# A change to a kernel

A Trainium2 kernel in Tile for eight cores. Each change is traced through the code before it is run; then its result is given, and at the end why.

## The inputs

From the reference program:

~~~python
D_MODEL = 2048
BATCH = 1
SEQ = 256
DEPTH = 1
PLE_DIM = 256
HGRN_HEADS = 8
HGRN_HEAD_DIM = 128
HGRN_WIDTH = HGRN_HEADS * HGRN_HEAD_DIM
HGRN_CHUNK = 64
MOBA_HEADS = 8
MOBA_HEAD_DIM = 128
MOBA_WIDTH = MOBA_HEADS * MOBA_HEAD_DIM
MOBA_BLOCK = 256
MOBA_TOPK = 3
MOBA_QBLOCK = 64
ROPE_THETA = 10000.0
N_GROUPS = 4
EXPERTS_PER_GROUP = 8
N_EXPERTS = N_GROUPS * EXPERTS_PER_GROUP
TOPK_IN_GROUP = 2
D_EXPERT = 512
MOE_ROW_BLOCK = 128
IN_COLS = 4 * HGRN_WIDTH + 3 * MOBA_WIDTH + 2 * D_MODEL
EPS = 1e-6
NEG_INF = -1e30
kernel_name = "hybrid_hgrn2_moba_hmoe_block"
_drawn_inputs = setup_float32
def setup_float32(seed: int = 0) -> dict:
    key = jax.random.key(0)
    ks = jax.random.split(key, 20)
    f32 = jnp.float32
    nrm = lambda k, shape, s: jax.random.normal(k, shape, f32) * s
    gain = lambda k, shape: 1.0 + 0.02 * jax.random.normal(k, shape, f32)
    return {
        "x": nrm(ks[0], (BATCH, SEQ, D_MODEL), 1.0),
        "p": nrm(ks[1], (DEPTH, BATCH, SEQ, PLE_DIM), 1.0),
        "norm_mix_g": gain(ks[2], (DEPTH, D_MODEL)),
        "w_in": nrm(ks[3], (DEPTH, D_MODEL, IN_COLS), D_MODEL ** -0.5),
        "hgrn_lb_raw": nrm(ks[4], (DEPTH + 1, HGRN_WIDTH), 0.5),
        "hgrn_norm_g": gain(ks[5], (DEPTH, HGRN_HEAD_DIM)),
        "w_up_hgrn": nrm(ks[6], (DEPTH, HGRN_WIDTH, D_MODEL), HGRN_WIDTH ** -0.5),
        "w_up_moba": nrm(ks[7], (DEPTH, MOBA_WIDTH, D_MODEL), MOBA_WIDTH ** -0.5),
        "w_out": nrm(ks[8], (DEPTH, D_MODEL, D_MODEL), D_MODEL ** -0.5),
        "norm_ffn_g": gain(ks[9], (DEPTH, D_MODEL)),
        "w_router_group": nrm(ks[10], (DEPTH, D_MODEL, N_GROUPS), D_MODEL ** -0.5),
        "w_router_expert": nrm(ks[11], (DEPTH, D_MODEL, N_EXPERTS), D_MODEL ** -0.5),
        "w_exp_gate": nrm(ks[12], (DEPTH, N_EXPERTS, D_MODEL, D_EXPERT), D_MODEL ** -0.5),
        "w_exp_up": nrm(ks[13], (DEPTH, N_EXPERTS, D_MODEL, D_EXPERT), D_MODEL ** -0.5),
        "w_exp_down": nrm(ks[14], (DEPTH, N_EXPERTS, D_EXPERT, D_MODEL), D_EXPERT ** -0.5),
        "norm_ple_g": gain(ks[15], (DEPTH, D_MODEL)),
        "w_ple_gate": nrm(ks[16], (DEPTH, D_MODEL, D_MODEL), D_MODEL ** -0.5),
        "w_ple_proj": nrm(ks[17], (DEPTH, PLE_DIM, D_MODEL), PLE_DIM ** -0.5),
        "norm_final_g": gain(ks[18], (D_MODEL,)),
    }
def setup_float32(seed=0):
    import zlib
    import numpy as np
    out = dict(_drawn_inputs(seed))
    spreads = {}
    factors = {'hgrn_norm_g': 3.319, 'norm_ple_g': 49.601, 'norm_final_g': 8.09, 'norm_ffn_g': 2.817}
    for name, (base, spread) in spreads.items():
        noise = np.random.default_rng([zlib.crc32(name.encode()), seed]).standard_normal(out[name].shape)
        drawn = base * np.exp(spread * noise) if base else spread * noise
        out[name] = __import__('jax').numpy.asarray(drawn.astype(out[name].dtype))
    for name, factor in factors.items():
        out[name] = (out[name] * factor).astype(out[name].dtype)
    return out
def setup_inputs():
    return {k: jnp.asarray(v).astype(jnp.bfloat16) for k, v in setup_float32(0).items()}
~~~

## The kernel

This version passes the check below. Parts that the changes do not touch are left out, as marked.

~~~python
import numpy as np
import ml_dtypes
from contextlib import ExitStack
import concourse.bass as bass
import concourse.tile as tile
from concourse import mybir
from concourse.libnrt import PhysicalAddress, get_dma_mask_from_physical, logical_to_physical_core_id
BF = mybir.dt.bfloat16
H16 = mybir.dt.float16
F32 = mybir.dt.float32
U8 = mybir.dt.uint8
I32 = mybir.dt.int32
A = mybir.ActivationFunctionType
O = mybir.AluOpType
AX = mybir.AxisListType
ET = mybir.EngineType
ALL8 = ("core_a", "core_b", "hbm")
GROUPS = [list(range(8))]
EPS = 1e-6
D = 2048
STEP = 32
NLE = "natural_log_exp_and_others"
EXPSET = "exp_and_others"
def input_shard_spec():
    return {
        "hgrn_lb_raw": (None, ALL8),
        "w_up_hgrn": (None, None, ALL8),
        "w_up_moba": (None, None, ALL8),
        "w_out": (None, None, ALL8),
        "norm_ffn_g": (None, ALL8),
        "w_router_group": (None, ALL8, None),
        "w_router_expert": (None, ALL8, None),
        "w_exp_gate": (None, ALL8, None, None),
        "w_exp_up": (None, ALL8, None, None),
        "w_exp_down": (None, ALL8, None, None),
        "norm_ple_g": (None, ALL8),
        "w_ple_gate": (None, None, ALL8),
        "w_ple_proj": (None, None, ALL8),
        "norm_final_g": (ALL8,),
    }
def _constants():
    p = np.arange(128)
    inv = (10000.0 ** (-np.arange(64, dtype=np.float32) / np.float32(64))).astype(np.float32)
    ang = np.arange(256, dtype=np.float32)[None, :] * inv[:, None]
    trig = np.concatenate([np.concatenate([np.cos(ang)] * 2, 0), np.concatenate([np.sin(ang)] * 2, 0)], 1)
    rot = np.zeros((128, 128))
    rot[p[:64] + 64, p[:64]] = -1.0
    rot[p[64:] - 64, p[64:]] = 1.0
    tri = (p[:, None] < p[None, :]).astype(np.float32)
    iota = np.tile(np.arange(32)[None, :], (128, 1))
    ehot = (p[:, None] // 32 == np.arange(4)[None, :]).astype(np.float32)
    b = np.concatenate([np.eye(128), tri, rot, iota, ehot, p[:, None] % 32], 1).astype(np.float32)
    m = [(p[:, None] == p[None, :])]
    for l in range(7):
        h = 1 << l
        s, t = p[:, None], p[None, :]
        m.append((s // (2 * h) == t // (2 * h)) & (s % (2 * h) < h) & (t % (2 * h) >= h))
    return trig.astype(np.float16), b.astype(ml_dtypes.bfloat16), np.concatenate(m, 1).astype(np.uint8)
def kernel(tc, ins, outs):
    nc = tc.nc
    trig, cb, cm = _constants()
    trig_d = nc.inline_tensor(trig, name="cst_trig")
    cb_d = nc.inline_tensor(cb, name="cst_bf16")
    cm_d = nc.inline_tensor(cm, name="cst_u8")
    pid = nc.partition_id()
    V, S, G, T, SP = nc.vector, nc.scalar, nc.gpsimd, nc.tensor, nc.sync
    w_in = ins["w_in"][0]
    with ExitStack() as ctx:
        ctx.enter_context(nc.allow_non_contiguous_dma("small parameter loads"))
        wp = ctx.enter_context(tc.sbuf_pool(name="wp", bufs=27))
        mp = ctx.enter_context(tc.sbuf_pool(name="mp", bufs=1))
        pp = ctx.enter_context(tc.psum_pool(name="pp", bufs=8))
        def ps(shape, dt=F32):
            return pp.tile(shape, dt, name="ps", tag="ps")
        def sb(name, shape, dt=F32, tag=None, bufs=None):
            if tag is None:
                return mp.tile(shape, dt, name=name)
            return mp.tile(shape, dt, name=name, tag=tag, bufs=bufs or 1)
        def tmp(name, shape=(128, 256), dt=F32):
            return mp.tile(list(shape), dt, name=name, tag="t1", bufs=8)
        def big(name, tag, dt, pat, **kw):
            n = 4160 if dt in (BF, H16) else 2080
            t = mp.tile([128, n], dt, name=name, tag=tag)
            return t[:, 0:n - n // 65].rearrange(pat, **kw)
        dmas = []
        def wload(srcs, shape, sub=None, into=None, grain=512):
            t = wp.tile([128] + shape, BF, name="w", tag="w") if into is None else into
            dsts = [t[:]] if sub is None else sub(t)
            for d_, s_ in zip(dsts, srcs):
                n_ = d_.shape[1]
                m_ = max(1, n_ * d_.shape[2] // grain)
                for h_ in range(m_):
                    r_ = slice(h_ * n_ // m_, (h_ + 1) * n_ // m_)
                    i_ = SP.dma_start(out=d_[:, r_], in_=s_[:, r_])
                    ahead = 6 if grain == 512 else 4
                    if len(dmas) >= ahead:
                        tc.add_manual_dep(
                            i_.ins, dmas[-ahead].ins.name,
                            mybir.DependencyInfo(mybir.DependencyClass.Sync, mybir.DependencyReason.DATA),
                            reason="pace the weight stream",
                        )
                    dmas.append(i_)
            return t
        def allgather(stream, send, recv, pat="R p f -> S p R f"):
            with tc.collective(replica_groups=GROUPS, shared_outs=[recv], sems=1, stream=stream) as cc:
                (r,) = cc.sems
                inc = cc.remote_dma_broadcast_einops(recv, send, remote_sem=r, repeat=pat)
                cc.wait_inc(r, inc, acquire=[recv])
        def to_rank0(stream, send, recv, a):
            with tc.collective(replica_groups=GROUPS, shared_outs=[recv[:, a]], sems=1, stream=stream) as cc:
                (r,) = cc.sems
                for arm in tc.SwitchCoreId([ET.Pool], n=256):
                    rank = arm.logical % 8
                    to = logical_to_physical_core_id(arm.logical - rank, arm.node_id_4, trn_type="TRN2")
                    pa, mask = PhysicalAddress.from_phys(to), get_dma_mask_from_physical(arm.pa.phys, to)
                    cc.remote_dma(recv[:, a, rank, :], send, remote_sem=r, pid=pa.pnc, routing_id=pa.rid, dma_engine_mask=mask)
                    if rank == 0:
                        n = 0
# ... lines 119 to 121 left out
                        cc.wait_inc(r, n, acquire=[recv[:, a]])
        def swap(stream, send, recv):
            with tc.collective(replica_groups=GROUPS, shared_outs=[recv], sems=1, stream=stream) as cc:
                (r,) = cc.sems
                for arm in tc.SwitchCoreId([ET.Pool], n=256):
                    rank = arm.logical % 8
                    to = logical_to_physical_core_id(arm.logical - rank + (rank ^ 1), arm.node_id_4, trn_type="TRN2")
                    pa, mask = PhysicalAddress.from_phys(to), get_dma_mask_from_physical(arm.pa.phys, to)
                    cc.remote_dma(recv, send, remote_sem=r, pid=pa.pnc, routing_id=pa.rid, dma_engine_mask=mask)
                    back = get_dma_mask_from_physical(to, arm.pa.phys)
                    cc.wait_inc(r, bin(back).count("1"), acquire=[recv])
        def kp(ap):
            return ap.rearrange("(k p) c -> p k c", p=128)
        def head_cols(base):
            return kp(w_in[:, bass.ds(pid * 128 + base, 128)])
        ctx.enter_context(tc.manual_schedule(engines={ET.PE, ET.Activation, ET.DVE, ET.SP}))
        cstb = sb("cstb", [128, 421], BF)
        S.dma_start(out=cstb[:], in_=cb_d[:, :])
        x_sb = big("x_sb", "B0", BF, "p (a d) -> p a d", a=2)
        xs = ins["x"][0].rearrange("(a p) d -> p a d", p=128)
        for a in range(2):
            SP.dma_start(out=x_sb[:, a, :], in_=xs[:, a, :])
        rows = sb("rows", [19, 128], BF)
        S.dma_start(out=rows[0:16, :], in_=ins["norm_mix_g"][0].rearrange("(k p) -> k p", p=128))
        SP.dma_start(out=rows[16:17, :], in_=ins["hgrn_norm_g"][:, :])
        SP.dma_start(out=rows[17:19, :], in_=ins["hgrn_lb_raw"][:, :])
        identb, trib, rotb = cstb[:, 0:128], cstb[:, 128:256], cstb[:, 256:384]
        iotab, ehot = cstb[:, 384:416], cstb[:, 416:420]
        own_, oth_, pair_ = pid % 2, (pid + 1) % 2, (pid // 2) * 256
        def pair_cols(base):
            return [wload([kp(w_in[kk * 1024:(kk + 1) * 1024, bass.ds(pair_ + base, 256)])], [8, 256], grain=1024) for kk in range(2)]
        w_fq = pair_cols(oth_ * 1024)
        w_vg = pair_cols(own_ * 1024 + 2048)
        cstm = sb("cstm", [128, 8, 128], U8)
        SP.dma_start(out=cstm[:], in_=cm_d[:, :].rearrange("p (l c) -> p l c", l=8))
        w_kq = pair_cols(oth_ * 1024 + 4096)
        trigf = sb("trigf", [128, 512], H16)
        SP.dma_start(out=trigf[:], in_=trig_d[:, :])
        w_mv = wload([head_cols(6144)], [16, 128], grain=1024)
        w_g = {}
        for nm, base in (("a", 7168), ("b", 9216)):
            for kk in range(2):
                w_g[nm, kk] = wload([kp(w_in[kk * 1024:(kk + 1) * 1024, bass.ds(pid * 256 + base, 256)])], [8, 256], grain=1024)
        w_uh = wload([kp(ins["w_up_hgrn"][0])], [8, 256])
        w_um = wload([kp(ins["w_up_moba"][0])], [8, 256])
        w_o = [wload([kp(ins["w_out"][0, kk * 1024:(kk + 1) * 1024, :])], [8, 256]) for kk in range(2)]
        gfin_b = sb("gfin_b", [128, 256], BF)
        wr_b = sb("wr_b", [128, 2, 36], BF)
        epsb = sb("epsb", [128, 1])
        V.memset(epsb[:], EPS)
        onesf = sb("onesf", [128, 256])
        G.memset(onesf[:], 1.0)
        onesb = sb("onesb", [128, 128], BF)
        G.memset(onesb[:], 1.0)
        identf = sb("identf", [128, 128])
        G.tensor_copy(out=identf[:], in_=identb)
        identh = sb("identh", [128, 128], H16)
        G.tensor_copy(out=identh[:], in_=identb)
        causal = sb("causal", [128, 128])
        G.tensor_scalar(out=causal[:], in0=trib, scalar1=-1e30, scalar2=None, op0=O.mult)
        acc = sb("acc", [128, 2, 128])
        G.memset(acc[:], 0.0)
        S.preload_act_table_set(NLE)
        ss0 = sb("ss0", [128, 2])
        jk = [sb("jk%d" % a, [128, D], BF, tag="B%d" % (4 + a)) for a in range(2)]
        S.activation(out=jk[0][:], in_=x_sb[:, 0, :], func=A.Square, accum_out=ss0[:, 0:1])
        pr = ps([128, 19], BF)
        T.transpose(pr[:], rows[:], identb[0:19, 0:19])
        par = sb("par", [128, 19])
        V.tensor_copy(out=par[:], in_=pr[:])
        g_mix, g_hn, lbr = par[:, 0:16], par[:, 16:17], par[:, 17:19]
        V.scalar_tensor_tensor(out=jk[1][:], in0=x_sb[:, 1, :], scalar=1.0, in1=x_sb[:, 1, :], op0=O.mult, op1=O.mult,
                               accum_out=ss0[:, 1:2])
        xh = big("xh", "B1", H16, "p (k t) -> p k t", k=16)
        xl = big("xl", "B2", H16, "p (k t) -> p k t", k=16)
        pts = []
        for k4 in range(4):
            pt = ps([128, 4, 256], BF)
            pts.append(pt)
            for k in range(4):
                for a in range(2):
                    T.transpose(pt[:, k, a * 128:(a + 1) * 128],
                                x_sb[:, a, (k4 * 4 + k) * 128:(k4 * 4 + k + 1) * 128], identb)
        rs = sb("rs", [128, 2])
        dg = tmp("dg", (128, 2, 128))
        th = sb("th", [128, 1])
        V.tensor_sub(out=th[:], in0=lbr[:, 0:1], in1=lbr[:, 1:2])
        V.tensor_scalar(out=th[:], in0=th[:], scalar1=-80.0, scalar2=None, op0=O.max)
        for k4 in range(4):
            for k in range(4):
                kt = k4 * 4 + k
                S.activation(out=xh[:, kt, :], in_=pts[k4][:, k, :], func=A.Copy, scale=g_mix[:, kt:kt + 1])
            if k4 == 0:
                S.activation(out=rs[:], in_=ss0[:], func=A.Ln, scale=1.0 / D, bias=epsb[:, 0:1])
                S.activation(out=rs[:], in_=rs[:], func=A.Exp, scale=-0.5)
                S.activation(out=th[:], in_=th[:], func=A.Exp, scale=-1.0)
            for k in range(4):
                kt = k4 * 4 + k
                V.scalar_tensor_tensor(out=xl[:, kt, :], in0=pts[k4][:, k, :], scalar=g_mix[:, kt:kt + 1],
                                       in1=xh[:, kt, :], op0=O.mult, op1=O.subtract)
            if k4 == 0:
                for a in range(2):
                    V.tensor_scalar(out=dg[:, a, :], in0=identf[:], scalar1=rs[:, a:a + 1], scalar2=None, op0=O.mult)
        rows2 = sb("rows2", [4, 128], BF)
        S.dma_start(out=rows2[0:2, :], in_=ins["norm_ple_g"][0].rearrange("(k p) -> k p", p=128))
        S.dma_start(out=rows2[2:4, :], in_=ins["norm_ffn_g"][0].rearrange("(k p) -> k p", p=128))
        gffn_b = sb("gffn_b", [128, 256], BF)
        grow = sb("grow", [1, 512], BF)
        S.dma_start(out=grow[:, 0:256], in_=ins["norm_ffn_g"][:, :])
        S.dma_start(out=grow[:, 256:512], in_=ins["norm_final_g"][:].rearrange("(a d) -> a d", a=1))
        S.dma_start(out=wr_b[:, :, 0:4], in_=kp(ins["w_router_group"][0]))
        S.dma_start(out=wr_b[:, :, 4:36], in_=kp(ins["w_router_expert"][0]))
        xo = sb("xo", [128, 2, 256], BF)
        G.tensor_copy(out=xo[:], in_=x_sb[:, :, bass.ds(pid * 256, 256)])
        S.preload_act_table_set(EXPSET)
        lb = sb("lb", [128, 1])
        V.tensor_scalar(out=lb[:], in0=th[:], scalar1=1.0, scalar2=None, op0=O.add)
        V.reciprocal(out=lb[:], in_=lb[:])
        hA = sb("hA", [128, 1])
        V.tensor_scalar(out=hA[:], in0=lb[:], scalar1=-0.5, scalar2=0.5, op0=O.mult, op1=O.add)
        hB = sb("hB", [128, 1])
        V.tensor_scalar(out=hB[:], in0=lb[:], scalar1=0.5, scalar2=0.5, op0=O.mult, op1=O.add)
        gn = sb("gn", [128, 1])
        V.tensor_scalar(out=gn[:], in0=g_hn, scalar1=0.5, scalar2=None, op0=O.mult)
        def projT(w, two):
            p_ = ps([128, 256])
            for kt in range(16):
                T.matmul(p_[:], lhsT=w(kt), rhs=xh[:, kt, :], start=kt == 0, stop=kt == 15 and not two)
                if two:
                    T.matmul(p_[:], lhsT=w(kt), rhs=xl[:, kt, :], start=False, stop=kt == 15)
            return p_
        def pair_proj(w, two, blocks=(0, 1), p_=None, mid=None):
            p_ = ps([128, 512]) if p_ is None else p_
            for kt in range(16):
                for b in blocks:
                    w_ = w[kt // 8][:, kt % 8, b * 128:(b + 1) * 128]
                    o_, first, last = p_[:, b * 256:(b + 1) * 256], kt == 0 and b == blocks[0], kt == 15 and b == blocks[-1]
                    T.matmul(o_, lhsT=w_, rhs=xh[:, kt, :], start=first, stop=last and not two)
                    if two:
                        T.matmul(o_, lhsT=w_, rhs=xl[:, kt, :], start=False, stop=last)
                if kt == 7 and mid is not None:
                    mid()
            return p_
        prb = ps([128, 256])
        p_fq = pair_proj(w_fq, False, mid=lambda: T.matmul(prb[:], lhsT=onesf[:, 0:128], rhs=dg[:].rearrange("p a t -> p (a t)"),
                                                           start=True, stop=True))
        rsB = sb("rsB", [128, 256])
        V.tensor_copy(out=rsB[:], in_=prb[:])
        cosR = sb("cosR", [128, 256], tag="cosR")
        sinR = sb("sinR", [128, 256])
        G.tensor_mul(out=cosR[:], in0=trigf[:, 0:256], in1=rsB[:])
        G.tensor_mul(out=sinR[:], in0=trigf[:, 256:512], in1=rsB[:])
        def flat(t):
            return t[:].rearrange("p k t -> p (k t)")
        def mine(t):
            return flat(t)[:, bass.ds(own_ * 256, 256)]
        def theirs(t):
            return flat(t)[:, bass.ds(oth_ * 256, 256)]
        def share(stream, p_, both, recv):
            z = tmp("z_" + stream)
            V.tensor_mul(out=z[:], in0=p_[:, bass.ds(oth_ * 256, 256)], in1=rsB[:])
            swap(stream, z[:], recv[:])
            V.tensor_mul(out=mine(both), in0=p_[:, bass.ds(own_ * 256, 256)], in1=rsB[:])
        z_fq = sb("z_fq", [128, 2, 256], tag="Ta")
        r_fq = sb("r_fq", [128, 256], tag="sndM0")
        share("fq", p_fq, z_fq, r_fq)
        def gate_z(p_, name):
            z = tmp(name)
            V.tensor_mul(out=z[:], in0=p_[:], in1=rsB[:])
            return z
        def tanh_half(z, name, out=None):
            t_ = tmp(name) if out is None else out
            S.activation(out=t_[:] if out is None else out, in_=z, func=A.Tanh, scale=0.5)
            return t_
        t_fq = sb("t_fq", [128, 2, 256], tag="x1")
        S.activation(out=mine(t_fq), in_=mine(z_fq), func=A.Tanh, scale=0.5)
        S.activation(out=theirs(t_fq), in_=r_fq[:], func=A.Tanh, scale=0.5)
        V.tensor_copy(out=theirs(z_fq), in_=r_fq[:])
        zq = z_fq[:, 1, :]
        fg = tmp("fg")
        V.tensor_scalar(out=fg[:], in0=t_fq[:, 0, :], scalar1=hA[:, 0:1], scalar2=hB[:, 0:1], op0=O.mult, op1=O.add)
        V.tensor_scalar(out=fg[:], in0=fg[:], scalar1=1e-19, scalar2=None, op0=O.max)
        kk_ = sb("kk", [128, 256], tag="kk")
        V.tensor_scalar(out=kk_[:], in0=fg[:], scalar1=-1.0, scalar2=1.0, op0=O.mult, op1=O.add)
        kk16 = sb("kk16", [128, 256], H16)
        G.tensor_copy(out=kk16[:], in_=kk_[:])
        q2 = sb("q2", [128, 256], tag="q2")
        V.scalar_tensor_tensor(out=q2[:], in0=t_fq[:, 1, :], scalar=1.0, in1=zq, op0=O.add, op1=O.mult)
        q16 = sb("q16", [128, 256], H16)
        G.tensor_copy(out=q16[:], in_=q2[:])
        S.preload_act_table_set(NLE)
        lf = tmp("lf")
        S.activation(out=lf[:], in_=fg[:], func=A.Ln)
        bb = sb("bb", [128, 256], tag="bb")
        V.tensor_tensor_scan(out=bb[:], data0=onesf[:], data1=lf[:], initial=0.0, op0=O.mult, op1=O.add)
        p_vg = pair_proj(w_vg, True)
        z_vg = sb("z_vg", [128, 2, 256], tag="Tb")
        dd = big("dd", "B0", F32, "p (l t) -> p l t", l=8)
        qd = sb("qd", [128, 8, 256], H16, tag="B5")
        kd = sb("kd", [128, 8, 256], H16, tag="B4")
        r_vg = sb("r_vg", [128, 256], tag="sndM1")
        share("vg", p_vg, z_vg, r_vg)
        for l in range(8):
            h = 1 << l
            nb = 256 // (2 * h)
            b3 = bb[:].rearrange("p (n s h) -> p n s h", s=2, h=h)
            d3 = dd[:, l, :].rearrange("p (n s h) -> p n s h", s=2, h=h)
            ref = b3[:, :, 0, h - 1:h].to_broadcast([128, nb, h])
            V.tensor_sub(out=d3[:, :, 0, :], in0=ref, in1=b3[:, :, 0, :])
            V.tensor_sub(out=d3[:, :, 1, :], in0=b3[:, :, 1, :], in1=ref)
            S.activation(out=dd[:, l, :], in_=dd[:, l, :], func=A.Exp)
            G.tensor_mul(out=kd[:, l, :], in0=dd[:, l, :], in1=kk_[:])
            if l in (4, 7):
                ls = slice(0, 4) if l == 4 else slice(4, 8)
                V.tensor_mul(out=qd[:, ls, :], in0=dd[:, ls, :], in1=q2[:].unsqueeze(1).to_broadcast([128, 4, 256]))
        def level(l):
            p_s = ps([128, 2, 128])
            for i in range(2):
                sl = slice(i * 128, (i + 1) * 128)
                if l < 0:
                    T.matmul(p_s[:, i, :], lhsT=kk16[:, sl], rhs=q16[:, sl], start=True, stop=True)
                else:
                    T.matmul(p_s[:, i, :], lhsT=kd[:, l, sl], rhs=qd[:, l, sl], start=True, stop=True)
            V.copy_predicated(out=acc[:], mask=cstm[:, l + 1:l + 2, :].to_broadcast([128, 2, 128]), data=p_s[:])
        def gate_proj(nm, j, two):
            return projT(lambda kt: w_g[nm, kt // 8][:, kt % 8, j * 128:(j + 1) * 128], two)
        p_kq = pair_proj(w_kq, False, (0,))
        level(-1)
        pair_proj(w_kq, False, (1,), p_kq)
        kr = sb("kr", [128, 512], H16)
        for b in range(2):
            S.activation(out=kr[:, b * 256:(b + 1) * 256], in_=p_kq[:, b * 256:(b + 1) * 256], func=A.Copy)
        p_mv = ps([128, 2, 128])
        for a in range(2):
            for kt in range(16):
                T.matmul(p_mv[:, a, :], lhsT=xh[:, kt, a * 128:(a + 1) * 128], rhs=w_mv[:, kt, :], start=kt == 0, stop=kt == 15)
        vm = sb("vm", [128, 2, 128], H16)
        for a in range(2):
            S.activation(out=vm[:, a, :], in_=p_mv[:, a, :], func=A.Copy, scale=rs[:, a:a + 1])
        gt = {"b": sb("gate_b", [128, 2, 256], tag="Ta")}
        p_gb0 = gate_proj("b", 0, False)
        p_r = ps([128, 512])
        T.matmul(p_r[:], lhsT=rotb, rhs=kr[:], start=True, stop=True)
        kq = sb("kq", [128, 2, 256], H16)
        skq = sb("skq", [128, 256], H16)
        def rope(who, out):
            ra, rb = tmp("ra"), tmp("rb")
            V.tensor_mul(out=ra[:], in0=p_kq[:, bass.ds(who * 256, 256)], in1=cosR[:])
            V.tensor_mul(out=rb[:], in0=p_r[:, bass.ds(who * 256, 256)], in1=sinR[:])
            V.tensor_add(out=out, in0=ra[:], in1=rb[:])
        rope(oth_, skq[:])
        r_kq = sb("r_kq", [128, 256], H16, tag="jk2")
        swap("kq", skq[:], r_kq[:])
        for l in range(0, 4):
            level(l)
        V.tensor_copy(out=theirs(z_vg), in_=r_vg[:])
        V.tensor_mul(out=gt["b"][:, 0, :], in0=p_gb0[:], in1=rsB[:])
        p_vh = ps([128, 2, 128])
        for a in range(2):
            T.transpose(p_vh[:, a, :], z_vg[:, 0, a * 128:(a + 1) * 128], identf[:])
        vh = sb("vh", [128, 2, 128], tag="vh")
        S.activation(out=vh[:], in_=p_vh[:], func=A.Copy)
        zog = z_vg[:, 1, :]
        og3 = sb("og3", [128, 256])
        V.tensor_scalar(out=og3[:], in0=zog, scalar1=-80.0, scalar2=None, op0=O.max)
        S.activation(out=og3[:], in_=og3[:], func=A.Exp, scale=-1.0)
        S.activation(out=og3[:], in_=og3[:], func=A.Ln, bias=onesf[:, 0:1])
        S.activation(out=og3[:], in_=og3[:], func=A.Exp, scale=-1.0)
        p_gb1 = gate_proj("b", 1, False)
        p_s7 = ps([128, 128])
        for l in range(4, 7):
            level(l)
        T.matmul(p_s7[:], lhsT=kd[:, 7, 0:128], rhs=qd[:, 7, 128:256], start=True, stop=True)
        V.scalar_tensor_tensor(out=og3[:], in0=og3[:], scalar=gn[:, 0:1], in1=zog, op0=O.mult, op1=O.mult)
        sc01 = sb("sc01", [128, 128])
        S.activation(out=sc01[:], in_=p_s7[:], func=A.Copy)
        rope(own_, mine(kq))
        V.tensor_copy(out=theirs(kq), in_=r_kq[:])
        p_o = ps([128, 256])
        T.matmul(p_o[:, 0:128], lhsT=vh[:, 0, :], rhs=acc[:, 0, :], start=True, stop=True)
        T.matmul(p_o[:, 128:256], lhsT=vh[:, 0, :], rhs=sc01[:], start=True, stop=False)
        T.matmul(p_o[:, 128:256], lhsT=vh[:, 1, :], rhs=acc[:, 1, :], start=False, stop=True)
        osq = tmp("osq")
        S.activation(out=osq[:], in_=p_o[:], func=A.Square)
        V.tensor_mul(out=gt["b"][:, 1, :], in0=p_gb1[:], in1=rsB[:])
        p_m = ps([128, 256])
        T.matmul(p_m[:], lhsT=onesf[:, 0:128], rhs=osq[:], start=True, stop=True)
        rso = tmp("rso")
        S.activation(out=rso[:], in_=p_m[:], func=A.Ln, scale=0.25 / 128.0, bias=epsb[:, 0:1])
        S.activation(out=rso[:], in_=rso[:], func=A.Exp, scale=-0.5)
        S.preload_act_table_set(EXPSET)
        V.tensor_mul(out=rso[:], in0=rso[:], in1=og3[:])
        oh = tmp("oh")
        V.tensor_mul(out=oh[:], in0=p_o[:], in1=rso[:])
        def hilo(send, src):
            V.tensor_copy(out=send[:, 0:256], in_=src)
            V.tensor_sub(out=send[:, 256:512], in0=src, in1=send[:, 0:256])
        sndH = sb("sndH", [128, 512], H16)
        evH = big("evH", "B3", H16, "p (r f) -> p r f", r=8)
        hilo(sndH, oh[:])
        allgather("e1h", sndH[:], evH)
        scale = 128.0 ** -0.5
        P_ = [sb("P0", [128, 128], H16), sb("P1", [128, 256], H16)]
        p_sc = []
        for a in range(2):
            n = 128 * (a + 1)
            p_s = ps([128, n])
            T.matmul(p_s[:], lhsT=kq[:, 1, a * 128:(a + 1) * 128], rhs=kq[:, 0, 0:n], start=True, stop=True)
            p_sc.append(p_s)
        p_ga0 = gate_proj("a", 0, True)
        for a in range(2):
            n = 128 * (a + 1)
            p_s = p_sc[a]
            sm = tmp("sm%d" % a)
            if a == 1:
                S.activation(out=sm[:, 0:128], in_=p_s[:, 0:128], func=A.Copy)
            V.tensor_add(out=sm[:, n - 128:n], in0=p_s[:, n - 128:n], in1=causal[:])
            mx = sb("mx%d" % a, [128, 1])
            V.reduce_max(out=mx[:], in_=sm[:, 0:n], axis=AX.X)
            V.tensor_scalar(out=mx[:], in0=mx[:], scalar1=-scale, scalar2=None, op0=O.mult)
            sumv = sb("sum%d" % a, [128, 1])
            S.activation(out=sm[:, 0:n], in_=sm[:, 0:n], func=A.Exp, scale=scale, bias=mx[:, 0:1], accum_out=sumv[:])
            V.reciprocal(out=sumv[:], in_=sumv[:])
            V.tensor_scalar(out=P_[a][:], in0=sm[:, 0:n], scalar1=sumv[:, 0:1], scalar2=None, op0=O.mult)
        S.activation(out=gt["b"][:], in_=gt["b"][:], func=A.Tanh, scale=0.5)
        gt["a"] = sb("gate_a", [128, 2, 256], tag="Tb")
        tanh_half(gate_z(p_ga0, "gz")[:], "", out=gt["a"][:, 0, :])
        p_t = ps([128, 3, 128], H16)
        T.transpose(p_t[:, 0, :], P_[0][:], identh[:])
        T.transpose(p_t[:, 1, :], P_[1][:, 0:128], identh[:])
        T.transpose(p_t[:, 2, :], P_[1][:, 128:256], identh[:])
        PT = sb("PT", [128, 3, 128], H16)
        V.tensor_copy(out=PT[:], in_=p_t[:])
        p_om = ps([128, 256])
        T.matmul(p_om[:, 0:128], lhsT=vm[:, 0, :], rhs=PT[:, 0, :], start=True, stop=True)
        T.matmul(p_om[:, 128:256], lhsT=vm[:, 0, :], rhs=PT[:, 1, :], start=True, stop=False)
        T.matmul(p_om[:, 128:256], lhsT=vm[:, 1, :], rhs=PT[:, 2, :], start=False, stop=True)
        sndA = sb("sndA", [128, 256], H16)
        evA = sb("evA", [128, 8, 256], H16, tag="B4")
        V.tensor_copy(out=sndA[:], in_=p_om[:])
        allgather("e1a", sndA[:], evA[:])
        def up_h(j):
            p_ = ps([128, 256])
            for r in range(8):
                for i in range(2):
                    T.matmul(p_[:], lhsT=w_uh[:, r, j * 128:(j + 1) * 128], rhs=evH[:, r, i * 256:(i + 1) * 256],
                             start=r == 0 and i == 0, stop=r == 7 and i == 1)
            return p_
        def gated(nm, j, p_):
            m_ = tmp("m" + nm)
            V.scalar_tensor_tensor(out=m_[:], in0=gt[nm][:, j, :], scalar=1.0, in1=p_[:], op0=O.add, op1=O.mult)
            return m_
        def up_m(j):
            p_ = ps([128, 256])
            for r in range(8):
                T.matmul(p_[:], lhsT=w_um[:, r, j * 128:(j + 1) * 128], rhs=evA[:, r, :], start=r == 0, stop=r == 7)
            return p_
        sndM = [sb("sndM%d" % j, [128, 512], H16, tag="sndM%d" % j) for j in range(2)]
        evM = []
        def merge(j, ma, p_):
            m_ = gated("b", j, p_)
            V.tensor_add(out=m_[:], in0=m_[:], in1=ma[:])
            hilo(sndM[j], m_[:])
            evM.append(big("evM%d" % j, "B%d" % j, H16, "p (r f) -> p r f", r=8))
            allgather("e2%d" % j, sndM[j][:], evM[j])
# ... lines 487 to 496 left out
        V.tensor_copy(out=par2[:], in_=pr2[:])
        g_ple, g_ffn = par2[:, 0:2], par2[:, 2:4]
        V.tensor_scalar(out=g_ple, in0=g_ple, scalar1=1.0 / 32.0, scalar2=None, op0=O.mult)
        p_gr = ps([128, 512])
        T.matmul(p_gr[:], lhsT=onesb[0:1, :], rhs=grow[:], start=True, stop=True)
        V.tensor_scalar(out=gfin_b[:], in0=p_gr[:, 256:512], scalar1=1.0 / 16.0, scalar2=None, op0=O.mult)
        V.tensor_copy(out=gffn_b[:], in_=p_gr[:, 0:256])
# ... lines 504 to 509 left out
        def x1_mm(j, a, rs_):
            for r in rs_:
                kt = 2 * r + j
                for i in range(2):
                    T.matmul(p_x[a][:], lhsT=evM[j][:, r, i * 256 + a * 128:i * 256 + (a + 1) * 128],
                             rhs=w_o[kt // 8][:, kt % 8, :], start=j == 0 and r == 0 and i == 0,
                             stop=j == 1 and r == 7 and i == 1)
# ... lines 517 to 521 left out
        def x1_out(a):
            V.scalar_tensor_tensor(out=x1[:, a, :], in0=p_x[a][:], scalar=0.5, in1=xo[:, a, :], op0=O.mult, op1=O.add)
            S.activation(out=jk2[:], in_=x1[:, a, :], func=A.Square, accum_out=lgs[:, a, 36:37])
            p_xt = ps([128, 2, 128])
            for j in range(2):
                T.transpose(p_xt[:, j, :], x1[:, a, j * 128:(j + 1) * 128], identf[:])
            V.tensor_copy(out=x1T[:, :, a * 128:(a + 1) * 128], in_=p_xt[:])
        def logits(a):
            for j in range(2):
                T.matmul(p_l[a][:], lhsT=x1T[:, j, a * 128:(a + 1) * 128], rhs=wr[:, j, :], start=j == 0, stop=j == 1)
            V.tensor_copy(out=lgs[:, a, 0:36], in_=p_l[a][:])
# ... lines 533 to 545 left out
        V.tensor_mul(out=x1g[:].rearrange("p (a c) -> p a c", a=2), in0=x1[:], in1=gffn_b[:].unsqueeze(1).to_broadcast([128, 2, 256]))
        lg = sb("lg", [128, 2, 40])
        V.tensor_reduce(out=lg[:].rearrange("p a f -> p (a f)"), in_=evL[:].rearrange("p r f -> p f r"), axis=AX.X, op=O.add)
        rs2 = sb("rs2", [128, 2, 1])
        S.activation(out=rs2[:], in_=lg[:, :, 36:37], func=A.Ln, scale=1.0 / D, bias=epsb[:, 0:1])
        S.activation(out=rs2[:], in_=rs2[:], func=A.Exp, scale=-0.5)
        gmx = sb("gmx", [128, 2, 1])
        V.reduce_max(out=gmx[:], in_=lg[:, :, 0:4], axis=AX.X)
        goh = sb("goh", [128, 2, 4])
        V.tensor_tensor(out=goh[:], in0=lg[:, :, 0:4], in1=gmx[:].to_broadcast([128, 2, 4]), op=O.is_equal)
        V.tensor_scalar(out=goh[:], in0=goh[:], scalar1=1e30, scalar2=-1e30, op0=O.mult, op1=O.add)
# ... lines 557 to 565 left out
        V.tensor_tensor(out=selb[:], in0=em[:], in1=m8[:, :, 1:2].to_broadcast([128, 2, 32]), op=O.is_ge)
# ... lines 567 to 571 left out
        V.tensor_scalar(out=sel[:], in0=selb[:], scalar1=-512.0, scalar2=512.0, op0=O.mult, op1=O.add)
        pos = sb("pos", [128, 2, 32], BF)
        V.tensor_add(out=pos[:], in0=sel[:], in1=p_c[:])
# ... lines 575 to 577 left out
        def choose(chosen, pos_):
            for h in range(2):
                for a in range(2):
                    es = slice(16 * h, 16 * h + 16)
                    V.tensor_tensor(out=chosen[:, a, :].rearrange("p (e s) -> p e s", e=32)[:, es, :],
                                    in0=iotab.unsqueeze(1).to_broadcast([128, 16, 32]),
                                    in1=pos_[:, a, es].unsqueeze(2).to_broadcast([128, 16, 32]), op=O.is_equal)
        choose(selm, pos)
        def alltoall(stream, send, recv):
            with tc.collective(replica_groups=GROUPS, shared_outs=[recv], sems=1, stream=stream) as cc:
                (r_,) = cc.sems
                inc = cc.remote_dma_broadcast_einops(recv, send, remote_sem=r_, rearrange="R p S f -> S p R f")
                cc.wait_inc(r_, inc, acquire=[recv])
# ... lines 591 to 609 left out
        V.reduce_max(out=most[:], in_=p_n[:], axis=AX.X)
        most_i = sb("most_i", [128, 1], I32)
        V.tensor_copy(out=most_i[:], in_=most[:])
        gd = sb("gd", [128, 2, 4])
        V.tensor_sub(out=gd[:], in0=lg[:, :, 0:4], in1=gmx[:].to_broadcast([128, 2, 4]))
        V.tensor_mul(out=gd[:], in0=gd[:], in1=rs2[:].to_broadcast([128, 2, 4]))
# ... lines 616 to 620 left out
        V.tensor_copy(out=own[:, :, 0:4], in_=em[:, :, bass.ds(pid * 4, 4)])
        V.tensor_copy(out=own[:, :, 4:5], in_=m8[:, :, 1:2])
        V.tensor_sub(out=own[:], in0=own[:], in1=m8[:, :, 0:1].to_broadcast([128, 2, 5]))
        V.tensor_mul(out=own[:], in0=own[:], in1=rs2[:].to_broadcast([128, 2, 5]))
        eo = sb("eo", [128, 2, 5])
        S.activation(out=eo[:], in_=own[:], func=A.Exp)
        S.preload_act_table_set(EXPSET)
        den = sb("den", [128, 2, 1])
        V.scalar_tensor_tensor(out=den[:], in0=eo[:, :, 4:5], scalar=1.0, in1=gsum[:], op0=O.add, op1=O.mult)
        V.reciprocal(out=den[:], in_=den[:])
        inf5 = sb("inf5", [128, 2, 5])
        V.tensor_mul(out=inf5[:, :, 0:4], in0=eo[:, :, 0:4], in1=den[:].to_broadcast([128, 2, 4]))
        V.tensor_copy(out=inf5[:, :, 4:5], in_=rs2[:])
        selmf = sb("selmf", [128, 2, 128], tag="cosR")
        G.tensor_copy(out=selmf[:], in_=selm[:, :, bass.ds(pid * 128, 128)])
        ev6 = mp.tile([128, 2, 8, 130], F32, name="ev6", tag="B3")
# ... lines 637 to 645 left out
        for kq_ in range(4):
            ch = {}
            for e in range(4):
                for nm, w_ in (("g", wg_d), ("u", wu_d)):
                    n_ = kq_ * 8 + 2 * e + (nm == "u")
                    ch[nm, e] = wload([w_[e, kq_ * 512:(kq_ + 1) * 512, :].rearrange("(k p) f -> p k f", p=128)], [4, 512],
                                      into=spare.get(n_))
            for k in range(4):
                kt = kq_ * 4 + k
                for nm, p_ in (("g", p_gate), ("u", p_up)):
                    for e in range(4):
                        T.matmul(p_[32 * e:32 * e + 32, :], lhsT=xg[:, kt // 2, kt % 2, 32 * e:32 * e + 32], rhs=ch[nm, e][:, k, :],
                                 start=kt == 0, stop=kt == 15, tile_position=(0, 32 * e))
            if kq_ == 0:
                p_i = ps([128, 5])
                for a in range(2):
                    T.matmul(p_i[:], lhsT=selmf[:, a, :], rhs=inf5[:, a, :], start=a == 0, stop=a == 1)
        def slot_scales(p_):
            slot = sb("slot", [128, 5], tag="slot")
            V.tensor_copy(out=slot[:], in_=p_[:])
            rs_s = slot[:, 4:5]
            wtmp = sb("wtmp", [128, 4], tag="wtmp")
            V.tensor_mul(out=wtmp[:], in0=slot[:, 0:4], in1=ehot)
            ws = sb("ws", [128, 1], tag="ws")
            V.reduce_sum(out=ws[:], in_=wtmp[:], axis=AX.X)
# ... lines 671 to 673 left out
            V.tensor_scalar(out=wsr[:], in0=ws[:], scalar1=rs_s, scalar2=hrs[:, 0:1], op0=O.mult, op1=O.mult)
            return hrs, wsr
        def glu(p_gate, p_up, scales, tg, actT):
            hrs, wsr = scales
            S.activation(out=tg, in_=p_gate[:], func=A.Tanh, scale=hrs[:, 0:1])
            V.scalar_tensor_tensor(out=tg, in0=tg, scalar=1.0, in1=p_gate[:], op0=O.add, op1=O.mult)
            act = sb("act", [128, 512], BF, tag="kk")
            V.scalar_tensor_tensor(out=act[:], in0=p_up[:], scalar=wsr[:, 0:1], in1=tg, op0=O.mult, op1=O.mult)
            p_at = ps([128, 4, 128], BF)
            for k in range(4):
                T.transpose(p_at[:, k, :], act[:, k * 128:(k + 1) * 128], identb)
            V.tensor_copy(out=actT[:], in_=p_at[:])
        scales = slot_scales(p_i)
        actT = sb("actT", [128, 4, 128], BF, tag="q2")
        glu(p_gate, p_up, scales, sb("tg", [128, 1024], F32, tag="B5")[:, 0:512], actT)
        expand = sb("expand", [32, 32, 32], BF, tag="B5")
        G.tensor_copy(out=expand[:], in_=identb[0:32, 0:32].unsqueeze(2).to_broadcast([32, 32, 32]))
        slot_i = sb("slot_i", [128, 1])
        G.tensor_copy(out=slot_i[:], in_=cstb[:, 420:421])
        selT2 = big("selT", "B0", BF, "p (r t) -> p r t", r=16)
        selT = selT2[:, 0:8, :]
        def slots_T(pos_, dst):
            p_pt2 = ps([32, 256], BF)
            for a in range(2):
                T.transpose(p_pt2[:, a * 128:(a + 1) * 128], pos_[:, a, :], identb)
            posT = sb("posT", [32, 256], BF, tag="posT")
            V.tensor_copy(out=posT[:], in_=p_pt2[:])
            for r in range(8):
                p_r = ps([128, 256])
                T.matmul(p_r[:], lhsT=expand[:, 4 * r:4 * r + 4, :].rearrange("k e s -> k (e s)"), rhs=posT[:], start=True, stop=True)
                V.tensor_scalar(out=dst[:, r, :], in0=p_r[:], scalar1=slot_i[:, 0:1], scalar2=None, op0=O.is_equal)
        slots_T(pos, selT)
        most_r = nc.values_load(most_i[0:1, 0:1], engines=[ET.PE, ET.Activation, ET.DVE, ET.Pool], min_val=0, max_val=256)
        def further(rd):
            with tc.If(most_r > STEP * rd):
# ... lines 709 to 715 left out
                gather("o3", chosen, send, recv[:])
                chosen_f = sb("chosen_f", [128, 2, 128], tag="cosR")
                G.tensor_copy(out=chosen_f[:], in_=chosen[:, :, bass.ds(pid * 128, 128)])
                p_ = ps([128, 5])
                for a in range(2):
                    T.matmul(p_[:], lhsT=chosen_f[:, a, :], rhs=inf5[:, a, :], start=a == 0, stop=a == 1)
                scales = slot_scales(p_)
                def load(src):
                    w = mp.tile([128, 512], BF, name="w1", tag="t1", bufs=8)
                    G.dma_start(out=w[:], in_=src)
                    return w
                pg, pu = ps([128, 512]), ps([128, 512])
                for kt in range(16):
                    for d_, p_ in ((wg_d, pg), (wu_d, pu)):
                        for e in range(4):
                            w = load(d_[e, kt * 128:(kt + 1) * 128, :])
                            T.matmul(p_[32 * e:32 * e + 32, :], lhsT=recv[:, kt // 2, kt % 2, 32 * e:32 * e + 32], rhs=w[:],
                                     start=kt == 0, stop=kt == 15, tile_position=(0, 32 * e))
                aT = sb("aT", [128, 4, 128], BF, tag="sndM0")
                glu(pg, pu, scales, sb("tg2", [128, 512], tag="Ta")[:], aT)
# ... lines 736 to 778 left out
        SP.dma_start(out=p_sb[:], in_=ins["p"][0, 0].rearrange("(a p) d -> p a d", p=128))
        w_pg.append(wload([kp(ins["w_ple_gate"][0, 1024:2048, :])], [8, 256]))
        for d_ in dmas[-4:]:
            tc.add_manual_dep(d_.ins, y_last.ins.name,
# ... lines 783 to 801 left out
        def keep_busy(n):
            p_w = ps([128, 256])
            for _ in range(n):
                T.matmul(p_w[:], lhsT=identb, rhs=selT[:, 0, :], start=True, stop=True)
# ... lines 806 to 828 left out
        V.tensor_copy(out=pT[:], in_=p_pt[:])
# ... lines 830 to 834 left out
        S.activation(out=hpp[:], in_=p_pp[:], func=A.Copy, scale=0.5)
# ... lines 836 to 841 left out
        V.tensor_scalar(out=ss2[:, 0:2], in0=p_ss[:], scalar1=1.0 / D, scalar2=EPS / 8.0, op0=O.mult, op1=O.add)
# ... lines 843 to 854 left out
        V.tensor_reduce(out=u2[:], in_=evS[:, :, 0:2].rearrange("p r f -> p f r"), axis=AX.X, op=O.add)
# ... lines 856 to 874 left out
        def scaled(a, rf):
            d3 = ev6[:, a, :, 0:128].bitcast(BF)
            o3 = ot[a][:].rearrange("p (r c) -> p r c", r=8)
            for h in range(2):
                r_ = slice(4 * h, 4 * h + 4)
                V.tensor_scalar(out=o3[:, r_, 0:168], in0=d3[:, r_, 0:168], scalar1=rf, scalar2=None, op0=O.mult)
                S.activation(out=o3[:, r_, 168:256], in_=d3[:, r_, 168:256], func=A.Copy, scale=rf)
                SP.dma_start(out=od[:, a, h * 1024:(h + 1) * 1024], in_=ot[a][:, h * 1024:(h + 1) * 1024])
        uf = [sb("uf%d" % a, [128, 1]) for a in range(2)]
        rf1 = sb("rf1", [128, 1])
        V.tensor_reduce(out=uf[0][:], in_=ev6[:, 0, :, 128:130], axis=AX.XY, op=O.add)
        def other():
            V.tensor_reduce(out=uf[1][:], in_=ev6[:, 1, :, 128:130], axis=AX.XY, op=O.add)
            S.activation(out=rf1[:], in_=uf[1][:], func=A.Ln)
            S.activation(out=rf1[:], in_=rf1[:], func=A.Exp, scale=-0.5, bias=l16[:, 0:1])
# ... lines 890 to 893 left out
~~~

## The check

Each version is built for the chip and then run in the instruction-level simulator with its race detector on. The run must end, and the outputs must be finite and agree with the reference within bounds. A version can fail by a data race, a semaphore race, a deadlock, NaN or inf, wrong values, a read of memory that it has not written, or a refusal by the build. The simulator fills memory that was never written with NaN and refuses most reads of bytes that still belong to an earlier tile. Tile gives a tile its slot at its first write; tiles of one tag take their slots in the order in which the code first writes them, while other ready work may be reordered; a deadlock over slots is found when the kernel is built.

## Change 1, to the kernel above

~~~diff
--- before.py
+++ after.py
@@ -1,5 +1,4 @@
 import numpy as np
-import ml_dtypes
 from contextlib import ExitStack
 import concourse.bass as bass
 import concourse.tile as tile
@@ -38,30 +37,13 @@
         "w_ple_proj": (None, None, ALL8),
         "norm_final_g": (ALL8,),
     }
-def _constants():
-    p = np.arange(128)
+def _trig():
     inv = (10000.0 ** (-np.arange(64, dtype=np.float32) / np.float32(64))).astype(np.float32)
     ang = np.arange(256, dtype=np.float32)[None, :] * inv[:, None]
-    trig = np.concatenate([np.concatenate([np.cos(ang)] * 2, 0), np.concatenate([np.sin(ang)] * 2, 0)], 1)
-    rot = np.zeros((128, 128))
-    rot[p[:64] + 64, p[:64]] = -1.0
-    rot[p[64:] - 64, p[64:]] = 1.0
-    tri = (p[:, None] < p[None, :]).astype(np.float32)
-    iota = np.tile(np.arange(32)[None, :], (128, 1))
-    ehot = (p[:, None] // 32 == np.arange(4)[None, :]).astype(np.float32)
-    b = np.concatenate([np.eye(128), tri, rot, iota, ehot, p[:, None] % 32], 1).astype(np.float32)
-    m = [(p[:, None] == p[None, :])]
-    for l in range(7):
-        h = 1 << l
-        s, t = p[:, None], p[None, :]
-        m.append((s // (2 * h) == t // (2 * h)) & (s % (2 * h) < h) & (t % (2 * h) >= h))
-    return trig.astype(np.float16), b.astype(ml_dtypes.bfloat16), np.concatenate(m, 1).astype(np.uint8)
+    return np.concatenate([np.cos(ang), np.sin(ang)], 1).astype(np.float16)
 def kernel(tc, ins, outs):
     nc = tc.nc
-    trig, cb, cm = _constants()
-    trig_d = nc.inline_tensor(trig, name="cst_trig")
-    cb_d = nc.inline_tensor(cb, name="cst_bf16")
-    cm_d = nc.inline_tensor(cm, name="cst_u8")
+    trig_d = nc.inline_tensor(_trig(), name="cst_trig")
     pid = nc.partition_id()
     V, S, G, T, SP = nc.vector, nc.scalar, nc.gpsimd, nc.tensor, nc.sync
     w_in = ins["w_in"][0]
@@ -132,11 +114,7 @@
                     cc.wait_inc(r, bin(back).count("1"), acquire=[recv])
         def kp(ap):
             return ap.rearrange("(k p) c -> p k c", p=128)
-        def head_cols(base):
-            return kp(w_in[:, bass.ds(pid * 128 + base, 128)])
         ctx.enter_context(tc.manual_schedule(engines={ET.PE, ET.Activation, ET.DVE, ET.SP}))
-        cstb = sb("cstb", [128, 421], BF)
-        S.dma_start(out=cstb[:], in_=cb_d[:, :])
         x_sb = big("x_sb", "B0", BF, "p (a d) -> p a d", a=2)
         xs = ins["x"][0].rearrange("(a p) d -> p a d", p=128)
         for a in range(2):
@@ -145,19 +123,43 @@
         S.dma_start(out=rows[0:16, :], in_=ins["norm_mix_g"][0].rearrange("(k p) -> k p", p=128))
         SP.dma_start(out=rows[16:17, :], in_=ins["hgrn_norm_g"][:, :])
         SP.dma_start(out=rows[17:19, :], in_=ins["hgrn_lb_raw"][:, :])
-        identb, trib, rotb = cstb[:, 0:128], cstb[:, 128:256], cstb[:, 256:384]
-        iotab, ehot = cstb[:, 384:416], cstb[:, 416:420]
+        diff = sb("diff", [128, 128], I32, tag="t1", bufs=8)
+        G.iota(diff[:], pattern=[[1, 128]], base=0, channel_multiplier=-1)
+        identb_, trib_, rotb_ = (sb(nm, [128, 128], BF) for nm in ("identb", "trib", "rotb"))
+        V.tensor_scalar(out=identb_[:], in0=diff[:], scalar1=0.0, scalar2=None, op0=O.is_equal)
+        V.tensor_scalar(out=trib_[:], in0=diff[:], scalar1=0.0, scalar2=None, op0=O.is_gt)
+        identb, trib, rotb = identb_[:], trib_[:], rotb_[:]
+        srow, tcol = (sb(nm, [128, 128], I32, tag="t1", bufs=8) for nm in ("srow", "tcol"))
+        G.iota(srow[:], pattern=[[0, 128]], base=0, channel_multiplier=1)
+        G.iota(tcol[:], pattern=[[1, 128]], base=0, channel_multiplier=0)
+        iota_ = sb("iota_", [128, 32], BF)
+        V.tensor_copy(out=iota_[:], in_=tcol[:, 0:32])
+        iotab = iota_[:]
+        slot_i32 = sb("slot_i32", [128, 1], I32)
+        V.tensor_scalar(out=slot_i32[:], in0=srow[:, 0:1], scalar1=31, scalar2=None, op0=O.bitwise_and)
+        slot_i = sb("slot_i", [128, 1])
+        V.tensor_copy(out=slot_i[:], in_=slot_i32[:])
+        xbits = sb("xbits", [128, 128], I32, tag="t1", bufs=8)
+        V.tensor_tensor(out=xbits[:], in0=srow[:], in1=tcol[:], op=O.bitwise_xor)
+        xf = sb("xf", [128, 128], tag="t1", bufs=8)
+        V.tensor_mul(out=xf[:], in0=xbits[:], in1=trib)
+        V.tensor_scalar(out=xbits[:], in0=xf[:].bitcast(I32), scalar1=23, scalar2=None, op0=O.logical_shift_right)
+        cstm = sb("cstm", [128, 8, 128], U8)
+        V.tensor_copy(out=cstm[:, 0, :], in_=identb)
+        for l in range(7):
+            V.tensor_scalar(out=cstm[:, l + 1, :], in0=xbits[:], scalar1=127.0 + l, scalar2=None, op0=O.is_equal)
+        neg = sb("neg", [128, 128], BF, tag="t1", bufs=8)
+        V.tensor_scalar(out=neg[:], in0=diff[:], scalar1=-64.0, scalar2=None, op0=O.is_equal)
+        V.scalar_tensor_tensor(out=rotb, in0=diff[:], scalar=64.0, in1=neg[:], op0=O.is_equal, op1=O.subtract)
         own_, oth_, pair_ = pid % 2, (pid + 1) % 2, (pid // 2) * 256
         def pair_cols(base):
             return [wload([kp(w_in[kk * 1024:(kk + 1) * 1024, bass.ds(pair_ + base, 256)])], [8, 256], grain=1024) for kk in range(2)]
         w_fq = pair_cols(oth_ * 1024)
         w_vg = pair_cols(own_ * 1024 + 2048)
-        cstm = sb("cstm", [128, 8, 128], U8)
-        SP.dma_start(out=cstm[:], in_=cm_d[:, :].rearrange("p (l c) -> p l c", l=8))
         w_kq = pair_cols(oth_ * 1024 + 4096)
-        trigf = sb("trigf", [128, 512], H16)
+        trigf = sb("trigf", [64, 512], H16)
         SP.dma_start(out=trigf[:], in_=trig_d[:, :])
-        w_mv = wload([head_cols(6144)], [16, 128], grain=1024)
+        w_mv = wload([kp(w_in[bass.ds(own_ * 1024, 1024), bass.ds(pair_ + 6144, 256)])], [8, 256], grain=1024)
         w_g = {}
         for nm, base in (("a", 7168), ("b", 9216)):
             for kk in range(2):
@@ -177,6 +179,12 @@
         G.tensor_copy(out=identf[:], in_=identb)
         identh = sb("identh", [128, 128], H16)
         G.tensor_copy(out=identh[:], in_=identb)
+        ehot_ = sb("ehot", [128, 4], BF)
+        G.affine_select(out=ehot_[:], in_=onesb[:, 0:4], pattern=[[-32, 4]], compare_op=O.is_ge, fill=0.0, base=0, channel_multiplier=1)
+        G.affine_select(out=ehot_[:], in_=ehot_[:], pattern=[[32, 4]], compare_op=O.is_ge, fill=0.0, base=31, channel_multiplier=-1)
+        ehot = ehot_[:]
+        twice = sb("twice", [64, 2, 64], H16)
+        G.tensor_copy(out=twice[:], in_=identb[0:64, 0:64].unsqueeze(1).to_broadcast([64, 2, 64]))
         causal = sb("causal", [128, 128])
         G.tensor_scalar(out=causal[:], in0=trib, scalar1=-1e30, scalar2=None, op0=O.mult)
         acc = sb("acc", [128, 2, 128])
@@ -269,8 +277,6 @@
         V.tensor_copy(out=rsB[:], in_=prb[:])
         cosR = sb("cosR", [128, 256], tag="cosR")
         sinR = sb("sinR", [128, 256])
-        G.tensor_mul(out=cosR[:], in0=trigf[:, 0:256], in1=rsB[:])
-        G.tensor_mul(out=sinR[:], in0=trigf[:, 256:512], in1=rsB[:])
         def flat(t):
             return t[:].rearrange("p k t -> p (k t)")
         def mine(t):
@@ -315,6 +321,8 @@
         bb = sb("bb", [128, 256], tag="bb")
         V.tensor_tensor_scan(out=bb[:], data0=onesf[:], data1=lf[:], initial=0.0, op0=O.mult, op1=O.add)
         p_vg = pair_proj(w_vg, True)
+        p_tr = ps([128, 512])
+        T.matmul(p_tr[:], lhsT=twice[:].rearrange("k a m -> k (a m)"), rhs=trigf[:], start=True, stop=True)
         z_vg = sb("z_vg", [128, 2, 256], tag="Tb")
         dd = big("dd", "B0", F32, "p (l t) -> p l t", l=8)
         qd = sb("qd", [128, 8, 256], H16, tag="B5")
@@ -345,19 +353,28 @@
             V.copy_predicated(out=acc[:], mask=cstm[:, l + 1:l + 2, :].to_broadcast([128, 2, 128]), data=p_s[:])
         def gate_proj(nm, j, two):
             return projT(lambda kt: w_g[nm, kt // 8][:, kt % 8, j * 128:(j + 1) * 128], two)
+        V.tensor_mul(out=cosR[:], in0=p_tr[:, 0:256], in1=rsB[:])
+        V.tensor_mul(out=sinR[:], in0=p_tr[:, 256:512], in1=rsB[:])
         p_kq = pair_proj(w_kq, False, (0,))
         level(-1)
         pair_proj(w_kq, False, (1,), p_kq)
         kr = sb("kr", [128, 512], H16)
         for b in range(2):
             S.activation(out=kr[:, b * 256:(b + 1) * 256], in_=p_kq[:, b * 256:(b + 1) * 256], func=A.Copy)
-        p_mv = ps([128, 2, 128])
-        for a in range(2):
-            for kt in range(16):
-                T.matmul(p_mv[:, a, :], lhsT=xh[:, kt, a * 128:(a + 1) * 128], rhs=w_mv[:, kt, :], start=kt == 0, stop=kt == 15)
+        p_mv = ps([128, 2, 256])
+        for a in range(2):
+            for k in range(8):
+                T.matmul(p_mv[:, a, :], lhsT=xh[:, bass.ds(own_ * 8 + k, 1), a * 128:(a + 1) * 128].rearrange("p k t -> p (k t)"),
+                         rhs=w_mv[:, k, :], start=a == 0 and k == 0, stop=a == 1 and k == 7)
+        smv = sb("smv", [128, 2, 128], tag="q2b")
+        for a in range(2):
+            S.activation(out=smv[:, a, :], in_=p_mv[:, a, bass.ds(oth_ * 128, 128)], func=A.Copy, scale=rs[:, a:a + 1])
+        r_mv = sb("r_mv", [128, 2, 128], tag="vh")
+        swap("mv", smv[:].rearrange("p a c -> p (a c)"), r_mv[:].rearrange("p a c -> p (a c)"))
+        omv = sb("omv", [128, 2, 128], tag="omv")
+        for a in range(2):
+            S.activation(out=omv[:, a, :], in_=p_mv[:, a, bass.ds(own_ * 128, 128)], func=A.Copy, scale=rs[:, a:a + 1])
         vm = sb("vm", [128, 2, 128], H16)
-        for a in range(2):
-            S.activation(out=vm[:, a, :], in_=p_mv[:, a, :], func=A.Copy, scale=rs[:, a:a + 1])
         gt = {"b": sb("gate_b", [128, 2, 256], tag="Ta")}
         p_gb0 = gate_proj("b", 0, False)
         p_r = ps([128, 512])
@@ -379,7 +396,7 @@
         p_vh = ps([128, 2, 128])
         for a in range(2):
             T.transpose(p_vh[:, a, :], z_vg[:, 0, a * 128:(a + 1) * 128], identf[:])
-        vh = sb("vh", [128, 2, 128], tag="vh")
+        vh = sb("vhh", [128, 2, 128])
         S.activation(out=vh[:], in_=p_vh[:], func=A.Copy)
         zog = z_vg[:, 1, :]
         og3 = sb("og3", [128, 256])
@@ -421,6 +438,7 @@
         hilo(sndH, oh[:])
         allgather("e1h", sndH[:], evH)
         scale = 128.0 ** -0.5
+        V.tensor_add(out=vm[:], in0=omv[:], in1=r_mv[:])
         P_ = [sb("P0", [128, 128], H16), sb("P1", [128, 256], H16)]
         p_sc = []
         for a in range(2):
@@ -688,8 +706,6 @@
         glu(p_gate, p_up, scales, sb("tg", [128, 1024], F32, tag="B5")[:, 0:512], actT)
         expand = sb("expand", [32, 32, 32], BF, tag="B5")
         G.tensor_copy(out=expand[:], in_=identb[0:32, 0:32].unsqueeze(2).to_broadcast([32, 32, 32]))
-        slot_i = sb("slot_i", [128, 1])
-        G.tensor_copy(out=slot_i[:], in_=cstb[:, 420:421])
         selT2 = big("selT", "B0", BF, "p (r t) -> p r t", r=16)
         selT = selT2[:, 0:8, :]
         def slots_T(pos_, dst):
~~~

### Trace

1. The hunks, in order.
 - Constants: `_constants`, `cb_d` and `cm_d` go; `trig_d` becomes [64,512] fp16.
 - `cstb` (842 bytes per partition) goes. `diff`, `srow`, `tcol`, `xbits`, `xf`, `neg` come under tag `t1`; `identb`, `trib`, `rotb`, `iota_`, `slot_i32`, `slot_i` are new, and `cstm` is now computed.
 - `trigf` shrinks to 64 partitions. `w_mv` becomes [8,256], half of the rows for two heads.
 - `ehot` and `twice` are built on GpSimd.
 - `cosR` and `sinR` move from GpSimd to VectorE and read the new PSUM tile `p_tr`.
 - `p_mv` becomes [128,2,256]. `smv` (tag `q2b`), `r_mv` (tag `vh`), `omv` and a swap on stream `mv` are new; `vh` becomes `vhh`.
 - `vm` is written later by an add. The old `slot_i` copy goes.

2. Identity, triangle and rotation. `G.iota(diff[:], pattern=[[1, 128]], base=0, channel_multiplier=-1)` gives column minus partition. Zero marks the identity; positive marks p < c, which is the old `tri`. The old rotation has -1 at row c+64 (diff -64) and +1 at row c-64 (diff 64). The new one is `(diff == 64) - neg`, with `neg` 1 at diff -64. At row 64, column 0 it gives -1; at row 0, column 64 it gives +1. Both match.

3. Do the masks match? `xbits` is s xor t, at most 127, and `V.tensor_mul(out=xf[:], in0=xbits[:], in1=trib)` writes it as fp32 where s < t and 0 elsewhere. The raw word shifted by 23 is 127 plus the index of the highest differing bit, or 0.
 - l=0: s=2, t=3, xor 1, exponent 127, chosen; the old test has 2//2 == 3//2, 0 < 1 and 1 >= 1.
 - l=3: s=5, t=9, xor 12, exponent 130, chosen; the old test with h=8 agrees.
 - l=6: s=0, t=127, exponent 133, chosen.
 For s >= t the word is 0 and matches none. The values stay below 2^24, and the Trainium skill (DVE scalar operands and raw-bit mode) makes bitwise work and shifts exact on the 32-bit lane. The shift overwrites `xbits` only after `xf` has consumed it. Mask 0 copies the identity.

4. Remaining constants. `srow & 31` equals p % 32, so `slot_i` holds the old column 420, converted through int32. `iota_` copies 0..31 from `tcol`. `ehot` keeps p - 32j >= 0 and then 31 - p + 32j >= 0: for p=40 only j=1 survives. `onesb` is set on the line before these selects. The in-place second select is a tracked dependence within partitions of the same core.

5. Does tag `t1` run out? Six of its eight slots hold the new tiles; `dg` takes the seventh and the first `share` tile the eighth. Their last readers are the `rotb`, `cstm` and `iota_` instructions, all early on VectorE and needing nothing from later tiles. Later tiles reuse drained slots, so no cycle forms.

6. Trigonometry. `twice` is two copies of a 64-identity, so `T.matmul(p_tr[:], lhsT=twice..., rhs=trigf[:])` contracts K=64 and gives row m the value trig[m % 64]. One 1 times an fp16 value is exact in fp32. The output is 512 fp32, one 2 KiB bank. GpSimd could not read it, but the multiplies are now `V.tensor_mul`, with one PSUM input each. They come before `rope`, the first reader of `cosR` and `sinR`.

7. Does `p_tr` stall PSUM? First writes run `pr`, four `pts`, `p_fq`, `prb`, `p_vg`; `p_tr` is ninth and needs the slot of `pr`, read once by the `par` copy. The readers of `p_tr` follow the level loop on VectorE, which waits on `bb` and ACT's exponentials, not on later PE work. `p_kq` and what follows take the slots of `pts`, `p_fq` and `prb`, whose readers precede them.

8. Values for MoBA. For core 3, `own_`=1, `pair_`=256: the load takes rows 1024..2047 and columns 6400..6655, heads 2 and 3. `own_ * 128` picks the second block, head 3, equal to the old pid*128 = 384. The peer, core 2, has rows 0..1023 and sends its `oth_ * 128` = 128 block, also head 3. The contracted activations are `xh` tiles `own_ * 8 + k`, 8..15 here, matching the weight rows. The index stays within 16.

9. The accumulation group of `p_mv`. 2 x 256 fp32 fill one bank. `start` is set only at a=0, k=0. The Trainium skill (PSUM) says such a matmul clears the bits over the whole bank in its quadrants, so a=1, k=0 finds clear bits and overwrites; k=1..7 add. A second start would have been harmful here, and the line `start=a == 0 and k == 0` avoids it.

10. Is a register-held offset legal for `lhsT`? Partition start remains 0 and only the free offset moves; each slice is 128 contiguous fp16 elements, aligned. The size-one k dimension is merged by `rearrange("p k t -> p (k t)")`. This is the first printed dynamic operand on TensorE; the Trainium skill does not say that it is barred. It stays a residual risk of a build refusal.

11. Swap. ACT writes `smv` whole, both a, scaled by `rs`; the peer scales by the same token statistics, so the sum is scaled alike. The `mv` send precedes its own wait in each arm, so two partners do not wait on each other's later step. It has its own semaphore. `r_mv` is acquired by `cc.wait_inc`, and the local `vh` was renamed to `vhh`, so the printed code has no second tenant in that slot while the add waits.

12. Who writes `vm` before `p_om`? `V.tensor_add(out=vm[:], in0=omv[:], in1=r_mv[:])` fills both halves, and is placed before the softmax and `p_om`. The inputs are [128,2,128] fp32 starting at partition 0. Rounding to fp16 occurs once, as before.

13. Space. Weight slots stay 4096 bytes. `smv`, `omv` and `vhh` add about 3 KiB; the constants roughly replace `cstb`. The total cannot be formed because tiles in omitted lines are unseen, and other users of `q2b` or `vh` there are unknown.

14. Weighing. No wrong index, unwritten read or unordered access is found. The riskiest new access is the remote write into `r_mv`, closed by `acquire=[recv]` before the add. What remains is build risk: the dynamic weight operand and about 3 KiB of space. A pass is forecast.

Verdict before the run: it passes the check (chance of passing: 73 in 100).

### Result

The version passed the check.

## Why change 1 passed

A near version deadlocked:

~~~text
concourse.bass_interp.DeadlockException: Deadlock detected!
Tile evM1_2957 (needed by I-2959, InstRemoteDMABroadcastHostgenTriggerAnt from kernel.py::87) is waiting for a slot of tag 'B1' of pool 'mp' (bufs=1); all of that tag's slots are held by xh_239.
Tile vh_2693 (needed by I-2694, InstActivation from kernel.py::400) is waiting for a slot of tag 'vh' (without tag= or offset=, a tile's tag is its name) of pool 'mp' (bufs=1); all of that tag's slots are held by r_mv_1607.
Tile xg_3106 (needed by I-3124, InstRemoteDMABroadcastHostgenTriggerAnt from kernel.py::605) is waiting for a slot of tag 'B4' of pool 'mp' (bufs=1); all of that tag's slots are held by evA_2840.
[cut]
~~~

From that version to this one:

~~~diff
--- before.py
+++ after.py
@@ -397,5 +397,5 @@
         for a in range(2):
             T.transpose(p_vh[:, a, :], z_vg[:, 0, a * 128:(a + 1) * 128], identf[:])
-        vh = sb("vh", [128, 2, 128])
+        vh = sb("vhh", [128, 2, 128])
         S.activation(out=vh[:], in_=p_vh[:], func=A.Copy)
         zog = z_vg[:, 1, :]
~~~

The change most easily breaks at the slot of tag `vh`. `r_mv = sb("r_mv", [128, 2, 128], tag="vh")` holds it (bufs=1) until its one reader, `V.tensor_add(out=vm[:], in0=omv[:], in1=r_mv[:])`, which stands after `allgather("e1h", ...)`.

In the near version the head tile was `sb("vh", [128, 2, 128])`. `sb` passes no tag there, and the message states the rule: "without tag= or offset=, a tile's tag is its name". The tile therefore needed the slot of `r_mv`; the message names both, `vh_2693` waiting on `r_mv_1607`.

ACT and DVE are under `manual_schedule`. `S.activation(out=vh[:], in_=p_vh[:], func=A.Copy)` stalls ACT. The later ACT `Exp` and `Ln` on `og3` never run, so VectorE stops at the `scalar_tensor_tensor` on `og3`, before the add. The add also follows `oh`, which needs `p_o` and so `vh`. Release waits on the add, the add on `vh`, and `vh` on the release. The stalled `B1` and `B4` tiles likely follow from this.

`vh = sb("vhh", [128, 2, 128])` gives the head tile a slot of its own. In the kernel before the change `tag="vh"` had, in the printed lines, only that tile. The rule comes from the message; the order comes from the code.

The trace in hindsight. The forecast was right. Step 11 decided it: "the local `vh` was renamed to `vhh`", though it drew no cycle, and step 14 named the remote write as the riskiest access instead.

Step 4 is false in "`onesb` is set on the line before these selects": the `identf` and `identh` copies stand between; the memset is still earlier on GpSimd. Step 5 misnames three last readers: the xor into `xbits` reads `srow` and `tcol` last, and the shift reads `xf` last; these too stand early on VectorE, so no cycle forms. Step 9 is too wide in "A second start would have been harmful here": all matmuls of a=0 are issued before those of a=1, and a start clears bits, not data, so with a stop at the end of each half as well the finished half would have kept its sums, as with `start=kt == 0, stop=kt == 15` in the kernel before the change. Step 11 is false in "its own wait in each arm": `cc.wait_inc` executes no wait by default; later accesses of `r_mv` wait for the count.

These counts hold: `p_tr` is ninth, six `t1` tiles are new, and the three new tiles of step 13 take 3 x 1024 bytes. The pass settles for build and simulator the doubts of steps 10 and 13, the latter resting on left-out lines. A chip run: not run.

To carry over. When a receive buffer borrows the tag of a later tile in a pool with bufs=1, compare the buffer's last read with that tile's first write, and count untagged tiles under their names; under a manual schedule a read that depends on the later tile closes a cycle.
